# A change to a kernel

A Trainium2 kernel in Tile. Each change is traced through the code before it is run; then its result is given, and at the end why.

## The inputs

From the reference program:

~~~python
D_MODEL = 1024
BATCH = 1
SEQ = 1024
DEPTH = 1
D_MIX = D_MODEL
ATT_WIDTH = D_MIX // 2
SSD_WIDTH = D_MIX - ATT_WIDTH
HEAD_DIM = 64
N_Q_HEADS = ATT_WIDTH // HEAD_DIM
N_KV_HEADS = 2
Q_PER_KV = N_Q_HEADS // N_KV_HEADS
ROPE_AXIS_DIM = HEAD_DIM // 2
ROPE_THETA = 10000.0
Q_BLOCK = 128
GRID_W = 64
SSD_HEAD_DIM = 64
SSD_HEADS = SSD_WIDTH // SSD_HEAD_DIM
SSD_GROUPS = 2
HEADS_PER_GROUP = SSD_HEADS // SSD_GROUPS
D_STATE = 128
CONV_WIDTH = 5
CONV_CH = SSD_WIDTH + 2 * SSD_GROUPS * D_STATE
CHUNK = 128
N_DIRS = 2
D_FF = 2816
PLE_DIM = 256
N_NORMS = 4
ALPHA = (2.0 * DEPTH) ** 0.25
BETA = (8.0 * DEPTH) ** -0.25
SPLIT_SIZES = [N_Q_HEADS * HEAD_DIM, N_KV_HEADS * HEAD_DIM, N_KV_HEADS * HEAD_DIM,
               SSD_WIDTH, SSD_WIDTH, SSD_GROUPS * D_STATE, SSD_GROUPS * D_STATE,
               N_DIRS * SSD_HEADS]
IN_PROJ_WIDTH = sum(SPLIT_SIZES)
SPLIT_POINTS = [int(v) for v in np.cumsum(SPLIT_SIZES)[:-1]]
LN_EPS = 1e-5
RMS_EPS = 1e-6
~~~

The reference program's inputs, by name, type and shape:

~~~text
x: float32 [1, 1024, 1024]
p: float32 [1, 1, 1024, 256]
ln_g: float32 [1, 4, 1024]
ln_b: float32 [1, 4, 1024]
ffn1_w_in: float32 [1, 1024, 5632]
ffn1_w_out: float32 [1, 2816, 1024]
w_in: float32 [1, 1024, 2320]
q_norm: float32 [1, 64]
k_norm: float32 [1, 64]
conv_w: float32 [1, 5, 1024]
conv_b: float32 [1, 1024]
dt_bias: float32 [1, 2, 8]
a_log: float32 [1, 2, 8]
d_skip: float32 [1, 8]
ssd_norm: float32 [1, 512]
w_out: float32 [1, 1024, 1024]
ffn2_w_in: float32 [1, 1024, 5632]
ffn2_w_out: float32 [1, 2816, 1024]
ple_w: float32 [1, 256, 1024]
ple_gate_w: float32 [1, 1024, 1024]
ple_gate_b: float32 [1, 1024]
~~~

## The kernel

This version passes the check below. Parts that the changes do not touch are left out, as marked.

~~~python
import math
from contextlib import ExitStack, contextmanager
import numpy as np
import concourse.bass as bass
import concourse.tile as tile
from concourse import mybir
F32 = mybir.dt.float32
F32R = mybir.dt.float32r
BF16 = mybir.dt.bfloat16
AF = mybir.ActivationFunctionType
ALU = mybir.AluOpType
AX = mybir.AxisListType
PSUM = bass.MemoryType.PSUM
DRAM = bass.MemoryType.DRAM
P = 128
S = 1024
D = 1024
NT = S // P
# ... lines 19 to 26 stand in the diff
SSDH = 8
ALPHA = 2.0 ** 0.25
LN_EPS = 1e-5
RMS_EPS = 1e-6
NEG = -1e30
class Layer:
    def __init__(self, ctx, tc, I, out):
        self.ctx, self.tc, self.nc, self.I, self.out = ctx, tc, tc.nc, I, out
        self.const = ctx.enter_context(tc.tile_pool(name="const", bufs=1))
        self.big = ctx.enter_context(tc.tile_pool(name="big", bufs=2, space=PSUM))
        self.sm = ctx.enter_context(tc.tile_pool(name="sm", bufs=4, space=PSUM))
        self.dram = ctx.enter_context(tc.tile_pool(name="dram", bufs=1, space=DRAM))
        self.small = ctx.enter_context(tc.tile_pool(name="small", bufs=4))
        self.xp = ctx.enter_context(tc.tile_pool(name="xp", bufs=1))
# ... lines 41 to 45 left out
    def psb(self):
        return self.big.tile([P, 1024], F32, name="big")
    def pss(self):
        return self.sm.tile([P, 512], F32, name="sm")
    @contextmanager
    def in_order(self, *engines):
        cur = self.nc.cur_bb
        traced = cur.bb.instructions
        last = traced[-1]
# ... lines 55 to 58 left out
        before = {}
# ... lines 60 to 64 left out
    def last(self, engine):
        traced = self.nc.cur_bb.bb.instructions
        return next(i for i in reversed(traced) if i.engine == engine)
    def behind(self, engine):
        return self.tc.issue_after(self.last(engine))
    def lo(self, out, full, hi, eng=None):
        (eng or self.nc.vector).tensor_tensor(out=out, in0=full, in1=hi.bitcast(F32), op=ALU.subtract)
    def open_ring(self, ctx, n):
        self.ring = ctx.enter_context(self.tc.tile_pool(name="ring", bufs=n, side="right"))
    def open_raw(self, ctx, n):
        self.rp = ctx.enter_context(self.tc.tile_pool(name="rawp", bufs=n, side="right"))
    def raw(self, src, n=1024):
# ... lines 77 to 79 left out
    def split(self, src, n=512, pool=None, eng=None):
        return self.split_into((pool or self.ring).tile([P, 2, 512], F32R, name="blk"), src, n, eng)
    def split_into(self, b, src, n=512, eng=None):
        self.nc.scalar.copy(out=b[:, 0, :n], in_=src)
        self.lo(b[:, 1, :n], src, b[:, 0, :n], eng)
        return b
    def wload(self, src, pool=None):
        r = self.raw(src)
        return [self.split(r[:, i * 512:(i + 1) * 512], pool=pool) for i in range(2)]
    def mm3(self, ps, pairs):
        n = 3 * len(pairs)
        i = 0
        for (ah, al), (bh, bl) in pairs:
            for a, b in ((ah, bl), (al, bh), (ah, bh)):
                self.nc.tensor.matmul(ps, lhsT=a, rhs=b, start=(i == 0), stop=(i == n - 1))
                i += 1
    def newton(self, r, v, n):
        V = self.nc.vector
        t = self.small.tile([P, 16], F32, name="rs_t")[:, :n]
        V.tensor_tensor(out=t, in0=r, in1=r, op=ALU.mult)
        V.tensor_tensor(out=t, in0=t, in1=v, op=ALU.mult)
        V.tensor_scalar(out=t, in0=t, scalar1=-0.5, scalar2=1.5, op0=ALU.mult, op1=ALU.add)
        V.tensor_tensor(out=r, in0=r, in1=t, op=ALU.mult)
# ... lines 103 to 105 left out
    def unit(self, h, u):
        return [self.xp.tile([P, 4, 512], F32R, name=f"x{'hl'[j]}{h}{u}") for j in range(2)]
    def new_xT(self):
        return [[self.unit(h, u) for u in range(2)] for h in range(2)]
    def tok(self, xT, t, ks=range(KD)):
        h, c = t // 4, slice((t % 4) * P, (t % 4 + 1) * P)
        return [tuple(x[:, k % 4, c] for x in xT[h][k // 4]) for k in ks]
    def load_ln(self, i, pool, names=("ln_g", "ln_b")):
        nc = self.nc
        g, b = (pool.tile([P, D], F32, name=n) for n in names)
        nc.sync.dma_start(out=g, in_=self.I["ln_g"][i:i + 1, :].broadcast_to([P, D]))
        nc.sync.dma_start(out=b, in_=self.I["ln_b"][i:i + 1, :].broadcast_to([P, D]))
        return g, b
    def ln_stats(self, a, size=512):
        nc = self.nc
        n = D // size
        st = self.small.tile([P, 4, 6], F32, name="ln_st")[:, :n]
        for i in range(n):
            nc.vector.bn_stats(st[:, i], a[:, i * size:(i + 1) * size])
        k = self.small.tile([P, 8], F32, name="ln_k")
        nc.vector.bn_aggr(k[:, 0:2], st)
        return self.ln_root(a, k, k[:, 1:2], 1.0)
# ... lines 128 to 146 left out
        V = self.nc.vector
# ... lines 148 to 152 left out
        V.scalar_tensor_tensor(out=t, in0=r, scalar=h, in1=r, op0=ALU.mult, op1=ALU.mult)
        V.scalar_tensor_tensor(out=s, in0=t, scalar=1.5, in1=r, op0=ALU.add, op1=ALU.mult)
# ... lines 155 to 158 left out
    def to_xT(self, a, xT, t):
        nc = self.nc
        ps = self.psb().rearrange("p (k t) -> p k t", t=P)
# ... lines 162 to 164 left out
        for u in range(2):
            hi, lo = (x[:, :, c] for x in xT[t // 4][u])
            nc.scalar.copy(out=hi, in_=ps[:, u * 4:u * 4 + 4])
            self.lo(lo, ps[:, u * 4:u * 4 + 4], hi)
    def pop(self, n=1):
        for _ in range(n):
            if self.pend:
                self.pend.pop(0)()
    def put(self, X, name, k, c, src):
        hi, lo = X[name]
        self.nc.scalar.copy(out=hi[:, k, c], in_=src)
        self.lo(lo[:, k, c], src, hi[:, k, c])
    def turn_blocks(self, X, *blocks):
        ps = self.psb().rearrange("p (u k t) -> p u k t", u=2, t=P)
        for u, (_, _, src) in enumerate(blocks):
            for k in range(4):
                self.nc.tensor.transpose(out=ps[:, u, k], in_=src[:, k * P:(k + 1) * P], identity=self.ident)
        for u, (name, t, _) in enumerate(blocks):
            self.put(X, name, slice(0, 4), slice((t % 4) * P, (t % 4 + 1) * P), ps[:, u])
    def product(self, w, x):
        ps = self.pss()
        wv = w.rearrange("p l (k c) -> p l k c", c=P)
        self.mm3(ps, [((wv[:, 0, k], wv[:, 1, k]), (x[0][:, k], x[1][:, k])) for k in range(4)])
        return ps
    def mixed_sums(self, g, u, tmp, G):
        a11, a12, a21, a22 = g[:, :512], g[:, 512:], u[:, :512], u[:, 512:]
        s1, s2, s3, s4 = (tmp.tile([P, 512], F32, name=f"s{i + 1}") for i in range(4))
        G.tensor_tensor(out=s1, in0=a21, in1=a22, op=ALU.add)
        G.tensor_tensor(out=s2, in0=s1, in1=a11, op=ALU.subtract)
        G.tensor_tensor(out=s3, in0=a11, in1=a21, op=ALU.subtract)
        G.tensor_tensor(out=s4, in0=a12, in1=s2, op=ALU.subtract)
        return s2, s1, s3, a22, s4
    def gate_blocks(self, g):
        return [self.split(g[:, i * 512:(i + 1) * 512]) for i in range(2)]
    def ffn_first(self, X, tmp, sg, g, between=None, mid=None, end=None):
# ... lines 200 to 204 left out
        for i, b in enumerate(("B11", "B21")):
            p.append(self.product(w[i], X[b]))
            for work in (mid, end)[i:i + 1]:
                if work:
                    work()
        self.nc.scalar.copy(out=p1, in_=p[0])
        self.nc.vector.tensor_tensor(out=sg[:, :512], in0=p1, in1=p[1], op=ALU.add)
        return p1, sg
# ... lines 213 to 219 stand in the diff
            for dst, src in made:
                nc.sync.dma_start(out=dst, in_=src)
            made.clear()
        def load(q):
            w1, w2 = (pool.tile([P, D], F32, name=n) for n in ("wr1", "wr2"))
            nc.sync.dma_start(out=w1, in_=wo[2 * q])
# ... lines 226 to 238 stand in the diff
            if n % 2:
# ... lines 240 to 261 stand in the diff
                return t
            if f % 2 == 0:
                put(0, h[:, lo])
                put(6, combine("h3", h[:, lo], h[:, hi]))
                even.append(h)
            else:
                e = even.pop()
                put(1, h[:, lo])
                put(3, h[:, hi])
                s1 = combine("h1", e[:, hi], h[:, hi], ALU.add)
                s2 = combine("h2", s1, e[:, lo])
# ... lines 273 to 279 stand in the diff
        b2, b1, b3, b22, b4 = blocks
        u2, u3, p5 = (tmp.tile([P, 512], F32, name=name) for name in ("u2", "u3", "p5"))
        V.tensor_tensor(out=u2, in0=p1, in1=self.product(b2, X["T2"]), op=ALU.add)
        if between:
            between()
        A.copy(out=p5, in_=self.product(b1, X["T1"]))
        V.tensor_tensor(out=u3, in0=u2, in1=self.product(b3, X["T3"]), op=ALU.add)
        G.tensor_tensor(out=u2, in0=u2, in1=p5, op=ALU.add)
        G.tensor_tensor(out=p5, in0=u3, in1=p5, op=ALU.add)
        V.tensor_tensor(out=u3, in0=u3, in1=self.product(b22, X["T4"]), op=ALU.add)
        V.tensor_tensor(out=sg[:, 512:], in0=u2, in1=self.product(b4, X["B22"]), op=ALU.add)
        A.activation(out=sg, in_=sg, func=AF.Silu)
        V.tensor_tensor(out=sg[:, :512], in0=sg[:, :512], in1=u3, op=ALU.mult)
        V.tensor_tensor(out=sg[:, 512:], in0=sg[:, 512:], in1=p5, op=ALU.mult)
        to(sg)
    def ffn_h(self, X, wi, tmp, store, pre=(), done=0, aside=None, mark=None):
        def first(f):
            g, u = self.raw(wi[f, 0]), self.raw(wi[f, 1])
            p1, sg = pre[f] if f < len(pre) else self.ffn_first(X, tmp, tmp.tile([P, S], F32, name="sg"), g)
            return (g, u, tmp), p1, sg
        prev = mixed = None
        for f in range(done, NF + 1):
            s = first(f) if f < NF else None
            if f == done and mark:
                with self.tc.issue_after(mark):
                    mixed = self.mixed_sums(*s[0], self.nc.vector)
            self.pop(2)
# ... lines 307 to 404 stand in the diff
        acc = [pools[t // 4].tile([P, D], F32, name=f"acc{i}_{t}") for t in range(NT)]
        def load(t0, m):
            for t in range(t0, t0 + 4):
# ... lines 408 to 442 stand in the diff
        def norm(n):
            while count["ln"] < min(n, NT):
                t = count["ln"]
                self.ln_apply(*stats[t], lnp)
                if after:
                    after(t, acc[t])
                count["ln"] += 1
# ... lines 450 to 464 stand in the diff
    def begin(self, pool, tmp, spare):
        nc, I = self.nc, self.I
        V, A = nc.vector, nc.scalar
        self.eD = self.dram.tile([NT, P, D], F32, name="eD")
        a = slice(0, 512)
        first = [pool.tile([P, 4, 512], F32, name=f"xET4{j}") for j in "hl"]
        first = [t[:, k] for t in first for k in range(4)]
        todo, kept = [], []
        def loaded(src):
            r, b = first.pop(0), self.ring.tile([P, 2, 512], F32R, name="blk")
            nc.sync.dma_start(out=r, in_=src)
            todo.append((b, r))
            return b
        def ple_unit(i, t, n):
            c = slice((t % 4) * P, (t % 4 + 1) * P)
            o = self.pss()
            self.mm3(o, [((pT[t // 4][k][:, 0, c], pT[t // 4][k][:, 1, c]), (we[n][k][:, 0], we[n][k][:, 1])) for k in range(2)])
            e = tmp.tile([P, 512], F32, name=("u2", "u3", "p5", "p1", "p1", "p1")[i % 6])
            kept.append((self.eD[t][:, n * 512:(n + 1) * 512], e))
# ... lines 484 to 498 left out
        for load in (load_e, load_p):
# ... lines 500 to 502 left out
        raws = []
        for k in range(4):
            for src in (I["xT"][:, k], I["xT"][:, k + 4]):
# ... lines 506 to 510 left out
                else:
                    raws.append([tmp.tile([P, 512], F32, name=n) for n in ("h1", "h2")])
# ... lines 513 to 521 left out
        X = dict(zip(("B11", "B21", "T1", "B22"), sum(self.new_xT(), [])))
        for n in ("T2", "T3", "T4"):
            X[n] = [pool.tile([P, 4, 512], F32R, name=f"xE{n}{j}") for j in "hl"]
# ... lines 525 to 529 left out
        def left(f, i):
# ... lines 531 to 547 left out
        units = [(t, n) for u in range(2) for n in range(2) for t in range(u * 4, u * 4 + 4)]
        for i, ((t, n), work) in enumerate(zip(units, beside)):
# ... lines 550 to 552 left out
        work = []
# ... lines 554 to 580 left out
    def in_proj(self, c, xT):
        nc, tc, I = self.nc, self.tc, self.I
        vpool = c.enter_context(tc.tile_pool(name="qkv", bufs=1))
        V = vpool.tile([P, NT, NKV, 2, HD], F32R, name="V")
# ... lines 585 to 591 left out
        with ExitStack() as c2:
            self.xn_pool, wk = (c2.enter_context(tc.tile_pool(name=n, bufs=2)) for n in ("xturn", "xwork"))
# ... lines 594 to 607 left out
        ps = self.pss()
# ... lines 609 to 617 left out
        ps = self.pss()
# ... lines 619 to 624 left out
    def qkv_part(self, c, xT):
        nc, tc, I = self.nc, self.tc, self.I
        Q, K, V = self.qkv
        tabs = c.enter_context(tc.tile_pool(name="tabs", bufs=1))
        wk = c.enter_context(tc.tile_pool(name="qwork", bufs=2))
# ... lines 630 to 635 left out
        def tables(nm, scale):
            w = self.bcast(tabs, f"w_{nm}", f"{nm}n", HD)
            ws = self.bcast(tabs, f"ws_{nm}", f"{nm}ns", HD)
            T1 = tabs.tile([P, NT, HD], F32, name="T1")
            T2 = tabs.tile([P, NT, HD], F32, name="T2")
# ... lines 641 to 643 left out
        def norm(ps, nh):
            v = ps.rearrange("p (h d) -> p h d", d=HD)
            sq = wk.tile([P, nh, HD], F32, name="sq")
            nc.scalar.activation(out=sq, in_=v, func=AF.Square)
            ss = self.small.tile([P, 16], F32, name="ss")[:, :nh]
            nc.vector.reduce_sum(ss, sq, axis=AX.X)
            nc.vector.tensor_scalar(out=ss, in0=ss, scalar1=1.0 / HD, scalar2=RMS_EPS, op0=ALU.mult, op1=ALU.add)
            r = self.small.tile([P, 16], F32, name="qr")[:, :nh]
            nc.gpsimd.tensor_tensor(out=r, in0=ss, in1=self.mhalf[:, :nh], op=ALU.pow)
            return v, nh, sq, ss, r
# ... lines 654 to 675 left out
        def kv_back(t, st):
# ... lines 677 to 679 left out
            def turn():
                pt = self.pss().rearrange("p (g j t) -> p g j t", g=NKV, j=2)
                for g in range(NKV):
                    for j in range(2):
                        nc.tensor.transpose(out=pt[:, g, j], in_=kd[:, g, j].rearrange("p a d -> p (a d)").bitcast(F32), identity=self.ident)
                nc.scalar.copy(out=K[:, :, :, t * P:(t + 1) * P], in_=pt)
# ... lines 686 to 689 left out
        def q_back(t, st):
# ... lines 691 to 693 left out
            def turn():
                pt = self.psb().rearrange("p (h t) -> p h t", t=P)
                qv = qs.bitcast(F32)
                for hh in range(NQ):
                    nc.tensor.transpose(out=pt[:, hh], in_=qv[:, hh].rearrange("p a d -> p (a d)"), identity=self.ident)
                nc.scalar.copy(out=Q[:, :, t * P:(t + 1) * P], in_=pt)
# ... lines 700 to 702 left out
        def step(t, ps, front, back):
            if len(late) > 1 or not front:
                late.pop(0)()
            st = front(t, ps) if front else None
            if los:
                self.lo(*los.pop())
            if backs:
                los.append(backs.pop()())
            if front:
                backs.append(lambda: back(t, st))
# ... lines 713 to 732 left out
        ps = self.psb()
# ... lines 734 to 738 left out
    def xbc_part(self, c, wk, xT, prep):
        nc, tc, I = self.nc, self.tc, self.I
        tabs = c.enter_context(tc.tile_pool(name="xtab", bufs=1))
# ... lines 742 to 754 left out
        for j in range(8):
# ... lines 756 to 760 left out
            else:
# ... lines 762 to 769 left out
                conv(j, a, p1, 512, 512, 512, S, True)
                conv(j, a, p0, 0, 512, 512, S, False)
# ... lines 772 to 776 left out
            if j < 6:
                xn = self.xn_pool.tile([P, NT, P], F32, name="xn_t")
                def turn(half, a=a, xn=xn, j=j):
                    pt = self.pss().rearrange("p (c t) -> p c t", t=P)
                    for q in range(4):
                        cc = half * 4 + q
                        nc.tensor.transpose(out=pt[:, q], in_=a[:, cc * P:(cc + 1) * P], identity=self.ident)
                    nc.scalar.copy(out=xn[:, half * 4:half * 4 + 4], in_=pt)
                    if half:
                        nc.sync.dma_start(out=self.xbn[:, :, j * P:(j + 1) * P].rearrange("c t d -> t c d"), in_=xn)
                self.pend += [lambda t=turn: t(0), lambda t=turn: t(1)]
    def z_part(self, c, xT, turn, between):
        nc, tc = self.nc, self.tc
# ... lines 790 to 799 stand in the diff
            nc.sync.dma_start(out=self.zd[t], in_=z)
    def ssd_prep(self, wk):
        nc, tc, I = self.nc, self.tc, self.I
        V = nc.vector
        N16 = NT * 16
        def tmp(nm, dt=F32):
# ... lines 806 to 808 left out
        V.tensor_scalar(out=m, in0=x, scalar1=-1.0, scalar2=None, op0=ALU.mult)
        V.tensor_tensor(out=u, in0=m, in1=x, op=ALU.max)
        nc.scalar.activation(out=u, in_=u, func=AF.Exp, scale=-1.0)
        V.tensor_scalar(out=den, in0=u, scalar1=2.0, scalar2=None, op0=ALU.add)
        V.reciprocal(den, den)
        V.tensor_tensor(out=z, in0=u, in1=den, op=ALU.mult)
        V.tensor_tensor(out=z2, in0=z, in1=z, op=ALU.mult)
        V.tensor_scalar(out=p, in0=z2, scalar1=1.0 / 19, scalar2=None, op0=ALU.mult)
        for d in (17, 15, 13, 11, 9, 7, 5, 3):
            V.scalar_tensor_tensor(out=p, in0=p, scalar=1.0 / d, in1=z2, op0=ALU.add, op1=ALU.mult)
        V.scalar_tensor_tensor(out=p, in0=p, scalar=1.0, in1=z, op0=ALU.add, op1=ALU.mult)
        V.tensor_scalar(out=m, in0=x, scalar1=0.0, scalar2=None, op0=ALU.max)
        V.scalar_tensor_tensor(out=x, in0=p, scalar=2.0, in1=m, op0=ALU.mult, op1=ALU.add)
        A = self.bcast(wk, "pa", "a_log", 16)
# ... lines 823 to 833 left out
        ps = self.pss()
# ... lines 835 to 851 left out
        V.tensor_tensor(out=self.sdt, in0=self.sdt, in1=self.dt, op=ALU.mult)
# ... lines 853 to 859 left out
        nc.scalar.copy(out=FT[0], in_=pr[0:64, 0:256].rearrange("p (d l) -> p d l", d=2))
        V.tensor_tensor(out=FT[1], in0=FT[0], in1=pl[0:64, 0:256].rearrange("p (d l) -> p d l", d=2), op=ALU.subtract)
        for w in range(2):
            parts = wk.tile([64, 3, 2, P], BF16, name="Fparts")
# ... lines 864 to 869 left out
    def attention(self, c, mixT):
        nc, tc = self.nc, self.tc
        Q, K, V = self.qkv
# ... lines 873 to 875 left out
        units = [(qh, hp, hh) for qh in range(2) for hp in range(NQ // 2) for hh in range(2)]
# ... lines 877 to 900 left out
        def turn(i):
            qh, hp, hh = units[i // 4]
            qt = i % 4
            pth, ptl = st[qh, hp, hh]
            pr = st.pop(i)
            los = []
            for half in range(2):
                pt = self.pss().rearrange("p (k t) -> p k t", t=P)
                for k in range(4):
                    kk = half * 4 + k
                    nc.tensor.transpose(out=pt[:, k], in_=pr[:, kk * P:(kk + 1) * P], identity=self.ident)
                hi = pth[:, half * 4:half * 4 + 4, qt * P:(qt + 1) * P]
                nc.scalar.copy(out=hi, in_=pt)
                los.append((ptl[:, half * 4:half * 4 + 4, qt * P:(qt + 1) * P], pt, hi))
            return los
# ... lines 916 to 939 left out
        def normalise():
# ... lines 941 to 943 left out
            R = self.pss()
# ... lines 945 to 947 left out
            hi, lo = (x[:, hp] for x in mixT[qh][0])
# ... lines 949 to 994 left out
        new = pool.tile([P, 512], F32, name="state")
# ... lines 996 to 1004 left out
    def ssd_tables(self, pool):
        nc, I, V = self.nc, self.I, self.nc.vector
# ... lines 1007 to 1020 left out
        for n in range(2):
            hs = slice(4 * n, 4 * n + 4)
# ... lines 1023 to 1035 left out
        V = nc.vector
# ... lines 1037 to 1097 left out
    def ssd_left(self, c, loaded, late, mixT, fillers):
        nc, tc = self.nc, self.tc
        V = nc.vector
# ... lines 1101 to 1104 left out
        def load(ch):
            if ch > 3:
                loaded[ch] = self.chunk(ch)
            y = two.tile([P, 512], F32, name="y2", bufs=4)
            nc.sync.dma_start(out=y, in_=self.yd[ch])
            zs = late.tile([P, 512], F32, name="zs")
            nc.sync.dma_start(out=zs, in_=self.zd[ch])
            rest[ch] = zs, y
        def turn(ch, y):
            pt = self.pss().rearrange("p (k t) -> p k t", t=P)
            for k in range(4):
                nc.tensor.transpose(out=pt[:, k], in_=y[:, k * P:(k + 1) * P], identity=self.ident)
            hi, lo = (x[:, :, (ch % 4) * P:(ch % 4 + 1) * P] for x in mixT[ch // 4][1])
            nc.scalar.copy(out=hi, in_=pt)
            self.lo(lo, pt, hi)
        st = None
        load(0)
        waiting = []
        for ch in range(NT):
# ... lines 1124 to 1142 left out
            waiting.append((ch, y))
            fillers[ch]()
            if len(waiting) > 2:
                turn(*waiting.pop(0))
        for w, filler in zip(waiting, fillers[NT:]):
            filler()
            turn(*w)
    def out_proj(self, t, half, wm, mixT, a):
        nc = self.nc
        for n in range(2):
            m = slice(n * 512, (n + 1) * 512)
            ps = self.pss()
            self.mm3(ps, [(x, (w[n][:, 0], w[n][:, 1])) for x, w in zip(self.tok(mixT, t, range(half * 4, half * 4 + 4)), wm)])
            nc.vector.scalar_tensor_tensor(out=a[:, m], in0=ps, scalar=1.0 / ALPHA, in1=a[:, m], op0=ALU.mult, op1=ALU.add)
    def gate(self, c, xT, turn, acc, wg, lnp):
        nc, tc, I = self.nc, self.tc, self.I
        wk = c.enter_context(tc.tile_pool(name="gwork", bufs=2))
        one = c.enter_context(tc.tile_pool(name="gone", bufs=1))
        gb = self.bcast(one, "gb", "ple_gate_b", D)
        for k in range(4):
            wg += self.wload(I["wg"][1, k])
        waiting = []
# ... lines 1165 to 1171 stand in the diff
                n = start // 512
# ... lines 1173 to 1179 stand in the diff
                nc.vector.tensor_tensor(out=s, in0=s, in1=e[:, m], op=ALU.mult)
                nc.vector.scalar_tensor_tensor(out=acc[t][:, m], in0=s, scalar=1.0 / ALPHA, in1=acc[t][:, m], op0=ALU.mult, op1=ALU.add)
            stats = self.ln_stats(acc[t], blocks[-1][1])
            if waiting:
                waiting.pop()()
            def apply(t=t, stats=stats):
                o = self.out[t * P:(t + 1) * P, :]
                self.ln_apply(*stats, lnp, 2 if t == NT - 1 else 1)
                for m in (slice(0, 512), slice(512, 1024)):
                    nc.sync.dma_start(out=o[:, m], in_=acc[t][:, m])
            waiting.append(apply)
        waiting.pop()()
    def dump(self, name, ap):
        if name in self.I.get("_dbg", {}):
            self.nc.sync.dma_start(out=self.I["_dbg"][name], in_=ap)
    def ffn_work(self, c, i, n=2):
# ... lines 1196 to 1198 left out
        class Work:
            def more(self):
                self.rest = c.enter_context(tc.tile_pool(name=f"fx{i}", bufs=1))
            def all(self):
                self.left = c.enter_context(tc.tile_pool(name=f"fl{i}", bufs=1))
            def tile(self, shape, dt, name):
                if name == "sg":
                    return out.tile(shape, dt, name=name)
                if name in ("h1", "h2"):
                    return self.left.tile(shape, dt, name=name)
                if name in ("u2", "u3", "p5", "h3"):
                    return self.rest.tile(shape, dt, name=name)
                return one.tile(shape, dt, name=name, bufs=n if name == "p1" else 1)
        return Work()
    def run(self):
        nc, tc, I = self.nc, self.tc, self.I
        stop = I.get("_stop", 99)
        pad = self.ctx.enter_context(tc.tile_pool(name="pad", bufs=1, side="right"))
        nc.gpsimd.memset(pad.tile([P, 8], F32, name="pad"), 0.0)
        wctx = ExitStack()
        self.open_ring(wctx, 10)
        rctx = ExitStack()
        self.open_raw(rctx, 5)
        y0 = self.dram.tile([NT, P, D], F32, name="y0")
        with ExitStack() as c:
            pool = c.enter_context(tc.tile_pool(name="xE", bufs=1))
# ... lines 1225 to 1231 stand in the diff
            mark = self.last(mybir.EngineType.DVE)
            self.ffn_rest(X, tmp, lambda h: store(0, h), blocks0, *pre[0], G=nc.vector)
            self.ffn_h(X, I["wi1"], tmp, store, pre, 1, steps, mark)
        with ExitStack() as c:
            rctx.close()
            def after(t, a):
# ... lines 1238 to 1244 stand in the diff
        if stop == 1:
            wctx.close()
            return
        self.open_raw(rctx, 2)
        dctx = ExitStack()
        self.decays = dctx.enter_context(tc.tile_pool(name="decays", bufs=1))
        tables = dctx.enter_context(tc.tile_pool(name="srows", bufs=1))
        with ExitStack() as c:
            self.in_proj(c, xT)
# ... lines 1254 to 1257 left out
            for n in ("xh01", "xl01"):
                r = self.xp.tile([P, 4, 512], F32, name=n).rearrange("p (a b) c -> p a (b c)", b=2)
                for i in range(2):
                    nc.sync.dma_start(out=r[:, i], in_=I["wm"][len(early)])
                    early.append(r[:, i])
            mixT = [[self.unit(h, 0)] for h in range(2)]
# ... lines 1264 to 1268 left out
        y2 = self.dram.tile([NT, P, D], F32, name="y2")
        self.yd = self.dram.tile([NT, P, 512], F32, name="yd")
        wm = [[], []]
        def weights(half):
# ... lines 1273 to 1295 left out
        lp = lctx.enter_context(tc.tile_pool(name="lnp1", bufs=1, side="right"))
        self.open_raw(rctx, 2)
        lnp = self.load_ln(1, lp)
        acc = {}
        junk = []
        def resident(t):
            acc[t] = ap.tile([P, D], F32, name="acc1")
# ... lines 1303 to 1305 left out
        def mixed(t):
            if t < 3:
                acc[t] = ap.tile([P, D], F32, name="acc1")
# ... lines 1309 to 1311 left out
            if t < 3 or t == NT - 1:
                stats = self.ln_stats(a)
            else:
                stats = self.ln_stats_act(a, junk[t % 2] if junk else lp.tile([P, 512], F32, name="xt2"))
# ... lines 1316 to 1327 left out
        with ExitStack() as xc:
            pool = xc.enter_context(tc.tile_pool(name="xE", bufs=1))
            X = {n: [pool.tile([P, 4, 512], F32R, name=f"xE{n}{j}") for j in "hl"] for n in ("T1", "T2", "T3")}
            X["B11"], X["B21"], X["B22"] = self.unit(0, 0), self.unit(0, 1), self.unit(1, 0)
            V = nc.vector
            lo, hi = slice(0, 512), slice(512, 1024)
            tmp = self.ffn_work(xc, 1, 3)
            junk.extend(tmp.tile([P, 512], F32, name=n) for n in ("s3", "s4"))
            def w(i, j, to=None):
                r = self.ring.tile([P, 1024], F32, name="blk") if to is None else to
# ... lines 1338 to 1343 left out
            def plain(t):
                self.turn_blocks(X, ("B11", t, acc[t][:, lo]), ("B21", t, acc[t][:, hi]))
# ... lines 1346 to 1379 left out
            X["T4"] = self.unit(1, 1)
            pre = []
            def last_ln():
                with self.behind(mybir.EngineType.Activation), self.behind(mybir.EngineType.DVE):
                    apply7()
            pre.append(self.ffn_first(X, tmp, sgs[0], g0))
            pre.append(self.ffn_first(X, tmp, sgs[1], sgs[1], between=last_ln))
            w2 = self.gate_blocks(sgs[2])
            s6, s7 = Sums(6), Sums(7)
            with self.in_order(mybir.EngineType.Activation, mybir.EngineType.DVE):
                for step in (s6.outer, s6.second, s6.turn12, s7.outer, s6.fourth, s6.turn34, s7.second):
                    step()
                left = self.mixed_sums(g0, u0, tmp, V)
                blocks0 = []
                def mid():
                    s7.turn12()
                    blocks0.extend(self.split(b) for b in left[:2])
                pre.append(self.ffn_first(X, tmp, sgs[2], w2, mid=mid, end=s7.turn34))
                s7.fourth()
# ... lines 1399 to 1405 stand in the diff
            tmp.all()
            _, wT, steps = self.right_sums(xc, 1, I["wo2"])
# ... lines 1408 to 1414 stand in the diff
def layer_kernel(tc, I, out):
    with ExitStack() as ctx:
        layer = Layer(ctx, tc, I, out)
        with layer.in_order(mybir.EngineType.PE):
            layer.run()
def host_arrays(inputs):
    f = {k: np.asarray(v, np.float32) if np.asarray(v).dtype == np.float32 else np.asarray(v) for k, v in inputs.items()}
    c = np.ascontiguousarray
    A = {}
    x = f["x"][0]
    A["x"] = c(x)
    A["xT"] = c(x.T.reshape(KD, P, S).transpose(1, 0, 2))
    A["pT"] = c(f["p"][0, 0].T.reshape(2, P, S).transpose(1, 0, 2))
    A["ln_g"] = c(f["ln_g"][0])
    A["ln_b"] = c(f["ln_b"][0])
    for i in (1, 2):
        w = f[f"ffn{i}_w_in"][0]
        A[f"wi{i}"] = c(w.reshape(KD, P, 2, NF, P).transpose(3, 2, 1, 0, 4).reshape(NF, 2, P, KD * P))
        A[f"wo{i}"] = c(f[f"ffn{i}_w_out"][0].reshape(NF, P, D))
# ... lines 1434 to 1482 left out
def kernel(**inputs):
# ... lines 1484 to 1486 left out
    arrays, I = {}, {}
    for name, a in host_arrays(inputs).items():
        arrays[f"in_{name}_dram"] = a
        I[name] = nc.dram_tensor(f"in_{name}_dram", a.shape, mybir.dt.from_np(a.dtype), kind="ExternalInput").ap()
# ... lines 1491 to 1495 left out
~~~

## The check

Each version is built for the chip and then run in the instruction-level simulator with its race detector on. The run must end, and the outputs must be finite and agree with the reference within bounds. A version can fail by a data race, a semaphore race, a deadlock, NaN or inf, wrong values, a read of memory that it has not written, or a refusal by the build. The simulator fills memory that was never written with NaN and refuses most reads of bytes that still belong to an earlier tile. Tile gives a tile its slot at its first write; tiles of one tag take their slots in the order in which the code first writes them, while other ready work may be reordered; a deadlock over slots is found when the kernel is built.

## Change 1, to the kernel above

~~~diff
--- before.py
+++ after.py
@@ -19,8 +19,7 @@
 KD = D // P
 DFF = 2816
 NF = DFF // P
-NS = 16
-GRP = 8
+NP = NF // 2
 HD = 64
 NQ = 8
 NKV = 2
@@ -213,7 +212,7 @@
     def right_sums(self, c, i, wo):
         nc, V = self.nc, self.nc.vector
         pool = c.enter_context(self.tc.tile_pool(name=f"wsum{i}", bufs=1))
-        to = self.dram.tile([NS // GRP, 4, P, GRP // 2, 512], F32, name=f"wT{i}")
+        to = [self.dram.tile([4, P, 512], F32, name=f"wT{i}_{q}") for q in range(NP)]
         lo, hi = slice(0, 512), slice(512, 1024)
         made = []
         def store():
@@ -226,13 +225,12 @@
             nc.sync.dma_start(out=w2, in_=wo[2 * q + 1])
             return w1, w2, pool.tile([P, 512], F32, name="wt2")
         def sums(q, w1, w2, t):
-            g, j = divmod(q, GRP // 2)
             V.tensor_tensor(out=w1[:, lo], in0=w1[:, hi], in1=w1[:, lo], op=ALU.subtract)
             V.tensor_tensor(out=t, in0=w2[:, hi], in1=w1[:, lo], op=ALU.subtract)
             V.tensor_tensor(out=w1[:, hi], in0=w2[:, hi], in1=w1[:, hi], op=ALU.subtract)
             V.tensor_tensor(out=w2[:, lo], in0=w2[:, lo], in1=t, op=ALU.subtract)
             for k, src in enumerate((w1[:, lo], t, w1[:, hi], w2[:, lo])):
-                made.append((to[g, k, :, j], src))
+                made.append((to[q][k], src))
         tiles = {}
         def step(n):
             q = n // 2
@@ -240,22 +238,17 @@
                 return sums(q, *tiles[q])
             with self.behind(mybir.EngineType.SP):
                 store()
-                if q < NS // 2:
+                if q < NP:
                     tiles[q] = load(q)
-        return pool, to, [lambda n=n: step(n) for n in range(NS + 1)]
+        return pool, to, [lambda n=n: step(n) for n in range(2 * NP + 1)]
     def left_factors(self, i, tmp):
         nc, V = self.nc, self.nc.vector
-        hS = self.dram.tile([NS // GRP, 7, P, GRP // 2, 512], F32, name=f"hS{i}")
-        hD = self.dram.tile([NF - NS, P, S], F32, name=f"hD{i}")
+        hS = [self.dram.tile([7, P, 512], F32, name=f"hS{i}_{j}") for j in range(NP)]
         lo, hi = slice(0, 512), slice(512, 1024)
         even = []
         def store(f, h):
-            if f >= NS:
-                nc.sync.dma_start(out=hD[f - NS], in_=h)
-                return
-            g, j = divmod(f // 2, GRP // 2)
             def put(k, src):
-                nc.sync.dma_start(out=hS[g, k, :, j], in_=src)
+                nc.sync.dma_start(out=hS[f // 2][k], in_=src)
             def combine(name, a, b, op=ALU.subtract):
                 t = tmp.tile([P, 512], F32, name=name)
                 V.tensor_tensor(out=t, in0=a, in1=b, op=op)
@@ -273,7 +266,7 @@
                 put(4, s1)
                 put(2, s2)
                 put(5, combine("h3", h[:, lo], s2))
-        return hS, hD, store
+        return hS, store
     def ffn_rest(self, X, tmp, to, blocks, p1, sg, between=None, G=None):
         nc = self.nc
         V, G, A = nc.vector, G or nc.gpsimd, nc.scalar
@@ -307,98 +300,92 @@
             if prev:
                 left = mixed if f == done + 1 and mark else self.mixed_sums(*prev[0], self.nc.gpsimd)
                 self.ffn_rest(X, tmp, lambda h: store(f - 1, h), [self.split(b) for b in left], *prev[1:])
-            if f >= 4 and aside:
+            for _ in range(0 if f < 4 or not aside else 2 if f % 4 == 0 and f > 4 else 1):
                 aside.pop(0)()
             prev = s
-    def ffn_out(self, t, hs, ws, acc):
-        c = slice((t % 4) * P, (t % 4 + 1) * P)
-        for n in range(2):
-            ps = self.pss()
-            self.mm3(ps, [((h[t // 4][:, 0, c], h[t // 4][:, 1, c]), (w[n][:, 0], w[n][:, 1])) for h, w in zip(hs, ws)])
-            a = acc[t][:, n * 512:(n + 1) * 512]
-            self.nc.vector.scalar_tensor_tensor(out=a, in0=ps, scalar=0.5 / ALPHA, in1=a, op0=ALU.mult, op1=ALU.add)
-    def pair(self):
+    def slot(self):
         names = [f"x{j}{h}{u}" for h in range(2) for u in range(2) for j in "hl"]
-        self.pairs = (getattr(self, "pairs", -1) + 1) % 8
-        return self.xp.tile([P, 4, 512], F32R, name=names[self.pairs]).rearrange("p (b l) c -> p b l c", l=2)
+        self.slots = (self.slots + 1) % 8
+        return self.xp.tile([P, 4, 512], F32R, name=names[self.slots])
     def ring_raw(self, src):
         r = self.ring.tile([P, 1024], F32, name="blk")
         self.nc.sync.dma_start(out=r, in_=src)
         return r
-    def ffn_strassen(self, c, hS, wo, wT, acc, load, during):
+    def ffn_strassen(self, c, hS, wo, wT, acc, load, hooks):
         nc = self.nc
         V, A = nc.vector, nc.scalar
-        M = {}
-        for i in (7, 5, 1, 6):
-            mp = c.enter_context(self.tc.tile_pool(name=f"macc{i}", bufs=1))
-            M[i] = [mp.tile([P, 2, 512], F32, name=f"M{i}{j}") for j in range(2)]
+        mp = c.enter_context(self.tc.tile_pool(name="macc", bufs=1))
         scale = 0.5 / ALPHA
         lo, hi = slice(0, 512), slice(512, 1024)
         C = {"11": (0, lo), "12": (0, hi), "21": (4, lo), "22": (4, hi)}
-        n = GRP // 2
-        def operand(src):
-            blocks = []
-            for u in range(n // 2):
-                r = self.ring.tile([P, 2, 512], F32, name="blk")
-                src(u, r)
-                b = self.pair()
-                A.copy(out=b[:, :, 0], in_=r)
-                V.tensor_tensor(out=b[:, :, 1], in0=r, in1=b[:, :, 0].bitcast(F32), op=ALU.subtract)
-                blocks += [b[:, i] for i in range(2)]
-            return blocks
-        def summed(d):
-            return lambda u, r: nc.sync.dma_start(out=r, in_=d[:, 2 * u:2 * u + 2])
-        def plain(f, m):
-            def src(u, r):
-                for i in range(2):
-                    nc.sync.dma_start(out=r[:, i], in_=wo[f + 4 * u + 2 * i][:, m])
-            return src
-        def product(left, right, to, first):
-            L, R = operand(left), operand(right)
-            for jp in range(2):
-                ps = None if to in C else self.psb()
-                for q in range(2):
-                    o = self.pss() if to in C else ps[:, q * 512:(q + 1) * 512]
-                    c = slice((jp * 2 + q) * P, (jp * 2 + q + 1) * P)
-                    self.mm3(o, [((l[:, 0, c], l[:, 1, c]), (r[:, 0], r[:, 1])) for l, r in zip(L, R)])
-                    if to in C:
-                        t, m = C[to]
-                        a = acc[t + jp * 2 + q][:, m]
-                        V.scalar_tensor_tensor(out=a, in0=o, scalar=scale, in1=a, op0=ALU.mult, op1=ALU.add)
-                if to not in C:
-                    m = M[to][jp].rearrange("p q c -> p (q c)")
-                    if first:
-                        A.activation(out=m, in_=ps, func=AF.Identity, scale=scale)
-                    else:
-                        V.scalar_tensor_tensor(out=m, in0=ps, scalar=scale, in1=m, op0=ALU.mult, op1=ALU.add)
-            if during:
-                during.pop(0)()
-        def add_sums(i, k):
-            for j in range(2):
-                V.tensor_tensor(out=M[i][j], in0=M[i][j], in1=M[k][j], op=ALU.add)
-        def add(to, i, j):
+        M = {}
+        products = ((0, lambda j: wo[2 * j][:, lo], 1), (1, lambda j: wo[2 * j + 1][:, lo], "11"), (2, lambda j: wT[j][1], 6),
+                    (4, lambda j: wT[j][0], 5), (5, lambda j: wo[2 * j + 1][:, hi], "12"), (3, lambda j: wT[j][3], "21"), (6, lambda j: wT[j][2], 7))
+        raws, parts = {}, {}
+        def fetch(n):
+            (k, right, _), j = products[n // NP], n % NP
+            raws[n] = self.ring.tile([P, 2, 512], F32, name="blk")
+            nc.sync.dma_start(out=raws[n][:, 0], in_=hS[j][k])
+            nc.sync.dma_start(out=raws[n][:, 1], in_=right(j))
+        def split(n):
+            r = raws.pop(n)
+            b = parts[n] = self.slot().rearrange("p (b l) c -> p b l c", l=2)
+            A.copy(out=b[:, :, 0], in_=r)
+            self.lo(b[:, :, 1], r, b[:, :, 0])
+        def quarter(to, q):
             t, m = C[to]
-            a = acc[t + j][:, m]
-            V.tensor_tensor(out=a, in0=a, in1=M[i][j // 2][:, j % 2], op=ALU.add)
-        for g in range(NS // GRP):
-            first, last = g == 0, g == NS // GRP - 1
-            f = g * GRP
-            for k, right, to in ((0, plain(f, lo), 1), (1, plain(f + 1, lo), "11"), (2, summed(wT[g, 1]), 6), (3, summed(wT[g, 3]), "21"),
-                                 (4, summed(wT[g, 0]), 5), (5, plain(f + 1, hi), "12"), (6, summed(wT[g, 2]), 7)):
-                if first and to in C:
-                    with self.behind(mybir.EngineType.SP):
-                        load(*C[to])
-                if last and k == 6:
-                    add_sums(6, 1)
-                    add_sums(5, 6)
-                product(summed(hS[g, k]), right, to, first)
-            if first:
-                with self.behind(mybir.EngineType.SP):
-                    load(*C["22"])
-        add_sums(6, 7)
-        add_sums(7, 5)
-        return [lambda to=to, i=i, j=j: add(to, i, j) for k in ((("11", 1), ("12", 5)), (("21", 6), ("22", 7))) for j in range(4) for to, i in k]
-    def ffn_y(self, c, i, x, hS, hD, wo, wT, weights, after=None):
+            return acc[t + q][:, m]
+        def onto(out, ps, a):
+            V.scalar_tensor_tensor(out=out, in0=ps, scalar=scale, in1=a, op0=ALU.mult, op1=ALU.add)
+        def add(to, i, q):
+            a = quarter(to, q)
+            V.tensor_tensor(out=a, in0=a, in1=M[i][q], op=ALU.add)
+        def evict(to, q, ps):
+            if to == 1:
+                A.activation(out=M[1][q], in_=ps, func=AF.Identity, scale=scale)
+            elif to == 6:
+                onto(M[1][q], ps, M[1][q])
+            elif to == 5:
+                onto(M[5][q], ps, M[1][q])
+            else:
+                for to in (to,) if to in C else ("21", "22"):
+                    onto(quarter(to, q), ps, quarter(to, q))
+        def behind(to):
+            with self.behind(mybir.EngineType.SP):
+                load(*C[to])
+        adds = [[], [("11", 1)], [], [], [("12", 5), ("22", 5), ("21", 1)], [], []]
+        loads = {(0, 5): "11", (1, 5): "12", (2, 5): "21", (3, 1): "22"}
+        n, fetched, made = 0, 0, 0
+        for p, (_, _, to) in enumerate(products):
+            if p == 0 or p == 3:
+                i = 1 if p == 0 else 5
+                M[i] = [mp.tile([P, 512], F32, name=f"M{i}{q}") for q in range(4)]
+            ps = [self.pss() for _ in range(4)] if p % 2 == 0 else [b[:, q * 512:(q + 1) * 512] for b in (self.psb(), self.psb()) for q in range(2)]
+            todo = [(t, i, q) for t, i in adds[p] for q in range(4)]
+            for j in range(NP):
+                while fetched < min(n + 9, NP * len(products)):
+                    fetch(fetched)
+                    fetched += 1
+                while made < min(n + 6, NP * len(products)):
+                    split(made)
+                    made += 1
+                if (p, j) in loads:
+                    behind(loads[p, j])
+                for work in hooks.get((p, j), ()):
+                    work()
+                b = parts.pop(n)
+                for q in range(4):
+                    cut = slice(q * P, (q + 1) * P)
+                    for i, (x, y) in enumerate(((0, 1), (1, 0), (0, 0))):
+                        nc.tensor.matmul(ps[q], lhsT=b[:, 0, x, cut], rhs=b[:, 1, y], start=j == i == 0, stop=j == NP - 1 and i == 2)
+                if j >= 3:
+                    for _ in range(2):
+                        if todo:
+                            add(*todo.pop(0))
+                n += 1
+            for q in range(4):
+                evict(to, q, ps[q])
+    def ffn_y(self, c, i, x, hS, wo, wT, weights, after=None):
         tc = self.tc
         tp = c.enter_context(tc.tile_pool(name=f"ysum{i}", bufs=1))
         pools = [c.enter_context(tc.tile_pool(name=f"acc{i}{side}", bufs=1, side=side)) for side in ("right", "left")]
@@ -408,35 +395,11 @@
                 self.nc.sync.dma_start(out=acc[t][:, m], in_=x(t)[:, m])
         other = c.enter_context(tc.tile_pool(name=f"other{i}", bufs=8))
         blocks = []
-        self.pairs = -1
-        def halves(into, src):
+        self.slots = -1
+        def in_other(src):
             r = self.ring_raw(src)
-            return [into(r[:, k * 512:(k + 1) * 512], k) for k in range(2)]
-        def in_ring(src):
-            return halves(lambda s, k: self.split(s), src)
-        def in_x(src):
-            b = self.pair()
-            return halves(lambda s, k: self.split_into(b[:, k], s), src)
-        def in_other(src):
-            blocks.extend(halves(lambda s, k: self.split(s, pool=other), src))
-        def tail(fs):
-            return zip(*[(load(hD[f - NS]), load(wo[f])) for f, load in fs])
-        f = NS
-        with ExitStack() as c2:
-            during = [lambda: None] * 4 + sum(([lambda w=w: in_other(w), lambda: None] for w in weights), [lambda: None] * 2)
-            adds = self.ffn_strassen(c2, hS, wo, wT, acc, load, during)
-            hs, ws = tail([(f, in_x), (f + 1, in_x)])
-            for t in range(NT):
-                self.ffn_out(t, hs, ws, acc)
-                for a in adds[t * 2:t * 2 + 2]:
-                    a()
-        lnp = self.load_ln(i, tp, ("s1", "s2"))
-        self.rp = c.enter_context(tc.tile_pool(name=f"rawy{i}", bufs=2))
-        more = f + 2 < NF
-        if more:
-            hs, ws = tail([(f + 2, in_x), (f + 3, in_x), (f + 4, in_ring), (f + 5, in_ring)])
-        units = [(h, u) for h in range(2) for u in range(2)]
-        units = (units * 2)[(self.pairs + 1) % 8 // 2:]
+            blocks.extend(self.split(r[:, k * 512:(k + 1) * 512], pool=other) for k in range(2))
+        lnp = []
         new = []
         stats = []
         count = dict(ln=0, turn=0)
@@ -450,15 +413,23 @@
         def turn(n):
             while count["turn"] < min(n, NT):
                 t = count["turn"]
-                norm(t + 3)
+                norm(t + 1)
                 if t % 4 == 0:
-                    new.append([self.unit(*units.pop(0)) for u in range(2)])
+                    if t == 0:
+                        self.slots = (NP * 7 - 5) % 8
+                    new.append([[self.slot() for _ in "hl"] for u in range(2)])
                 self.to_xT(acc[t], new, t)
                 count["turn"] += 1
-        for t in range(NT):
-            if more:
-                self.ffn_out(t, hs, ws, acc)
-                turn(min(t - 2, 4))
+        hooks = {(2 + k // 2, 2 + 5 * (k % 2)): [lambda w=w: in_other(w)] for k, w in enumerate(weights)}
+        hooks[1, 7] = [lambda: lnp.extend(self.load_ln(i, tp, ("s1", "s2")))]
+        for t in range(4):
+            hooks[5, 2 + 2 * t] = [lambda t=t: stats.append(self.ln_stats(acc[t]))]
+            hooks[5, 3 + 2 * t] = [lambda t=t: norm(t + 1)]
+            hooks[6, NP - 4 + t] = [lambda t=t: turn(t + 1)]
+        with ExitStack() as c2:
+            self.ffn_strassen(c2, hS, wo, wT, acc, load, hooks)
+        self.rp = c.enter_context(tc.tile_pool(name=f"rawy{i}", bufs=2))
+        for t in range(4, NT):
             stats.append(self.ln_stats(acc[t]))
             norm(t)
         return acc, new, blocks, tp, turn
@@ -790,10 +761,9 @@
         wk = c.enter_context(tc.tile_pool(name="zwork", bufs=2))
         self.zd = self.dram.tile([NT, P, 512], F32, name="zd")
         for t in range(NT):
-            turn(4)
             ps = self.pss()
             self.mm3(ps, [(x, (w[:, 0], w[:, 1])) for x, w in zip(self.tok(xT, t), self.wz)])
-            turn(t + 5)
+            turn(t + 3)
             between(t)
             z = wk.tile([P, 512], F32, name="z")
             nc.scalar.activation(out=z, in_=ps, func=AF.Silu)
@@ -1165,7 +1135,6 @@
         for t in range(NT):
             e = wk.tile([P, D], F32, name="ge")
             nc.sync.dma_start(out=e, in_=self.eD[t])
-            turn(4)
             blocks = [(0, 512), (512, 512)] if t < NT - 1 else [(0, 512), (512, 256), (768, 256)]
             for b, (start, size) in enumerate(blocks):
                 m, cut = slice(start, start + size), slice(start % 512, start % 512 + size)
@@ -1173,7 +1142,7 @@
                 ps = self.pss()[:, :size]
                 self.mm3(ps, [(x, (w[:, 0, cut], w[:, 1, cut])) for x, w in zip(self.tok(xT, t), wg[n * 8:n * 8 + 8])])
                 if b == 1:
-                    turn(t + 5)
+                    turn(t + 4)
                 s = wk.tile([P, 512], F32, name="gs")[:, :size]
                 nc.vector.tensor_tensor(out=s, in0=ps, in1=gb[:, m], op=ALU.add)
                 nc.scalar.activation(out=s, in_=s, func=AF.Sigmoid)
@@ -1225,7 +1194,7 @@
             tmp = self.ffn_work(c, 0, 3)
             tmp.more()
             tmp.all()
-            hS, hD, store = self.left_factors(0, tmp)
+            hS, store = self.left_factors(0, tmp)
             wpool, wT, steps = self.right_sums(c, 0, I["wo1"])
             with self.in_order(mybir.EngineType.Activation, mybir.EngineType.DVE):
                 X, pre, blocks0 = self.begin(pool, tmp, wpool)
@@ -1238,7 +1207,7 @@
                 nc.sync.dma_start(out=y0[t], in_=a)
                 if stop == 1:
                     nc.sync.dma_start(out=self.out[t * P:(t + 1) * P, :], in_=a)
-            _, xT, self.wz, _, turn = self.ffn_y(c, 0, lambda t: I["x"][t * P:(t + 1) * P, :], hS, hD, I["wo1"], wT, [I["wz"][k] for k in range(4)], after)
+            _, xT, self.wz, _, turn = self.ffn_y(c, 0, lambda t: I["x"][t * P:(t + 1) * P, :], hS, I["wo1"], wT, [I["wz"][k] for k in range(4)], after)
             self.z_part(c, xT, turn, lambda t: self.q_weights() if t == 4 else None)
             self.pop(8)
         rctx.close()
@@ -1399,7 +1368,7 @@
                 blocks0.extend(self.split(b) for b in left[2:])
             lctx.close()
             tmp.more()
-            hS, hD, store = self.left_factors(1, tmp)
+            hS, store = self.left_factors(1, tmp)
             self.ffn_rest(X, tmp, lambda h: store(0, h), blocks0, *pre[0], between=last_sums)
             actx.close()
             self.open_raw(rctx, 4)
@@ -1408,7 +1377,7 @@
             self.ffn_h(X, I["wi2"], tmp, store, pre, 1, steps)
         with ExitStack() as c:
             rctx.close()
-            acc, xT, wg, tp, turn = self.ffn_y(c, 2, lambda t: y2[t], hS, hD, I["wo2"], wT, [I["wg"][0, k] for k in range(4)])
+            acc, xT, wg, tp, turn = self.ffn_y(c, 2, lambda t: y2[t], hS, I["wo2"], wT, [I["wg"][0, k] for k in range(4)])
             self.gate(c, xT, turn, acc, wg, self.load_ln(3, tp, ("s1", "s2")))
         rctx.close()
         wctx.close()
~~~

### Trace

1. Hunks in order.
 - Constants: `NS`, `GRP` go, `NP = NF // 2` = 11 arrives.
 - `right_sums`: `to` becomes 11 DRAM tiles `[4, P, 512]`; 23 steps instead of 17.
 - `left_factors`: `hS` becomes 11 DRAM tiles `[7, P, 512]`; `hD` goes.
 - `ffn_h`: `aside` is popped once or twice per trip.
 - `ffn_out` and `pair` go; `slot` hands out the eight `xp` tags.
 - `ffn_strassen`: seven products, each accumulated over 11 pairs into four PSUM banks; pool `macc` holds eight 2 KiB tiles.
 - `ffn_y`: statistics, norms, weight loads and transposes become `hooks` inside the products; the tags for the new `xT` come from `slot`.
 - `z_part`, `gate`: `turn(t + 3)` and `turn(t + 4)`; the leading `turn(4)` goes.
 - `run`: call sites lose `hD`.

2. Does every step of `right_sums` run? `ffn_h` trips run f = 1..22 with `done` 1, and `aside` pops from f = 4: 19 trips, with an extra pop at f = 8, 12, 16, 20, giving 23. The list has 2·11 + 1 = 23 entries. The last, n = 22, is even, so it calls `store()`, and `if q < NP` is false for q = 11. The counts agree.

3. Are the DRAM factors all written? `store(f, h)` puts indices 0..6 for pair `f // 2`: 0 and 6 on even f; 1, 3, 4, 2, 5 on odd f. f runs 0..21, so j is 0..10. `wT[q]` gets k = 0..3 from the unchanged sums. Reads use `hS[j][k]`, `wT[j][1]`, `[0]`, `[3]`, `[2]` with the same pairing of k as before. These are fully written.

4. Is the algebra kept? The old end gave C11 += M1, C12 += M1+M6+M5, C21 += M1+M6+M7, C22 += M1+M6+M5+M7, beside direct products into "11", "12", "21". Now `M[1]` = P1, then P1+P6 after p = 2, and `M[5]` = P5 + `M[1]` after p = 3. C11 takes `M[1]` during p = 1, before p = 2 changes it. In p = 4, C12 and C22 take `M[5]`, and C21 takes `M[1]`. P7 goes to `("21", "22")`. The sums match. The twelve adds of p = 4 need six trips; j = 3..10 gives eight. The loads at (0, 5), (1, 5), (2, 5), (3, 1) precede the first use of each quarter.

5. PSUM and accumulation flags. An even product takes four `pss` tiles, one bank each; an odd product takes two `psb` tiles of two banks and splits them at 512 columns. So each `ps[q]` owns a whole bank, and `start=j == i == 0` clears only its own bits, as the Trainium skill's PSUM page requires of groups open together. `stop` falls on j = 10, i = 2. No hook takes a `pss` tile in an even product; `turn` takes `psb` in p = 6, when the accumulators are `pss`.

6. Ring and split depth. `fetch` runs to n + 9 with ten ring buffers, and nine fetches at n = 0 fit. `split` runs to n + 6 over eight slots; at n = 0 it fills 0..5. Slot reuse: part m takes tag m % 8, since `self.slots = -1` and `slot` increments first. In a middle trip, n = 40, part 45 takes tag 5, last held by part 37, whose matmuls are already traced. That depth is sound.

7. Which tags does the new `xT` get at the end? The hook `hooks[6, NP - 4 + t]` fires at j = 7, 8, 9, 10, that is n = 73, 74, 75, 76, since n = 66 + j. All 77 splits are traced by n = 71. Parts 72..76 hold tags 0, 1, 2, 3, 4. Left alone, `self.slots` is 76 % 8 = 4 and the next tag is 5, whose part 69 is finished. But `turn` writes `self.slots = (NP * 7 - 5) % 8` = 72 % 8 = 0, so the four `slot()` calls return tags 1, 2, 3, 4: hi and lo for u = 0 in tags 1 and 2, for u = 1 in tags 3 and 4. Those are the tags of parts 73, 74, 75 and 76.

8. Is any of these parts still needed? The hooks run before `b = parts.pop(n)` and its matmuls. At n = 73 parts 73..76 are all unread. `xp` has `bufs=1`, so the copy to u = 0 waits for the matmuls of 73 and 74, and the copy to u = 1 waits for 75 and 76.

9. Can TensorE reach those matmuls? `layer_kernel` wraps the run in `layer.in_order(mybir.EngineType.PE)`; part of its body is left out, but its name and use set TensorE's trace order. That order is: transposes of t = 0, matmuls 73, transposes of t = 1, matmuls 74, transposes of t = 2, matmuls 75, transposes of t = 3, matmuls 76. Each `to_xT` takes one `psb` tile, and `big` has `bufs=2`. The t = 0 and t = 1 transposes take both. The t = 2 transposes need the t = 0 tile released.

10. The release needs `nc.scalar.copy(out=hi, in_=ps[:, u * 4:u * 4 + 4])` and the low part for u = 1. Their targets are tags 3 and 4, which need matmuls 75 and 76. Matmuls 75 stand behind the t = 2 transposes on TensorE. So: t = 2 transposes → release of the first `psb` → copy into tag 3 → matmuls 75 → t = 2 transposes. The cycle contains no schedule choice except the PE order.

11. Could `psb` be spared elsewhere? The t = 1 tile writes the same u = 1 tags, so it is held as well, and no third buffer exists. Product 5's two `psb` tiles were evicted before p = 6 and do not help.

12. Remaining places. In `z_part`, tile 4 needs `turn(5)`, made at t = 2, and tile 7 needs `turn(8)`, made at t = 5. In `gate`, tile 4 needs `turn(5)` at t = 1 and tile 7 needs `turn(8)` at t = 4; both precede their matmuls. The gate's `s1`, `s2` reuse the old `lnp` tags while `ln_apply` of t = 7 is traced only at t = 4, after gate's first `apply`. Whether that closes depends on the left-out `ln_apply`. `macc` shrinks from 32 KiB to 16 KiB per partition, so space is eased there.

13. Weighing: the arithmetic, flags and DRAM traffic hold up. The reset of `self.slots` hands the turned blocks the four tags still owed to TensorE, and with two `psb` buffers this closes a slot cycle in the first `ffn_y`. It is met on every schedule that keeps TensorE's order, and should be found when the kernel is built. The gate's `lnp` overlap is later and only possible. The forecast is a deadlock.

Verdict before the run: it deadlocks (chance of passing: 10 in 100).

### Result

The version deadlocked.

~~~text
DeadlockException: Deadlock detected!
Tile T1_6411 (needed by I-6413, InstTensorScalarPtr from kernel.py::613) is waiting for a slot of tag 'T1' (without tag= or offset=, a tile's tag is its name) of pool 'tabs' (bufs=1); all of that tag's slots are held by T1_5911.
Tile T2_6412 (needed by I-6414, InstTensorScalarPtr from kernel.py::613) is waiting for a slot of tag 'T2' (without tag= or offset=, a tile's tag is its name) of pool 'tabs' (bufs=1); all of that tag's slots are held by T2_5912.
Tile big_5440 (needed by I-5441, InstMatmult from kernel.py::162) is waiting for a slot of tag 'big' (without tag= or offset=, a tile's tag is its name) of pool 'big' (bufs=2); all of that tag's slots are held by big_5390, big_5415.
Tile xh01_7594 (needed by I-7595, InstDMACopy from kernel.py::1230) is waiting for a slot of tag 'xh01' (without tag= or offset=, a tile's tag is its name) of pool 'xp' (bufs=1); all of that tag's slots are held by xh01_5387.
Tile xl01_5388 (needed by I-5401, InstTensorCopy from kernel.py::166) is waiting for a slot of tag 'xl01' (without tag= or offset=, a tile's tag is its name) of pool 'xp' (bufs=1); all of that tag's slots are held by xl01_5344.
If the tiles on a line above must be live at the same time, raise bufs= for their tag or give some of them another tag.
  line 1461, in kernel: with tile.TileContext(nc, schedule_with_timeline_sim=True) as tc:
~~~

## Trying a fix

Steps 7 to 10 found this. `xl01_5388` is tag 3, the high part for u = 1, and `xl01_5344` is part 75, still owed to TensorE; `big_5390` and `big_5415` are the two held `psb` tiles and `big_5440` the third. Without the reset, `slot` gives tags 5, 6, 7, 0, last held by parts 69 to 72, all used already.

~~~diff
--- before.py
+++ after.py
@@ -416,6 +416,4 @@
                 norm(t + 1)
                 if t % 4 == 0:
-                    if t == 0:
-                        self.slots = (NP * 7 - 5) % 8
                     new.append([[self.slot() for _ in "hl"] for u in range(2)])
                 self.to_xT(acc[t], new, t)
~~~

At n = 73 the counter stands at 4, so the first four tiles wait only for matmuls 69 to 72, which precede the transposes. The second four take tags 1 to 4 after the last product. No tile is added. The remaining risk is the one of step 12: the last norm of the second `ffn_y` is traced after the first applies of `gate`, which would close a cycle if the left-out `ln_apply` takes tiles. A pass is more likely. Chance of passing: 80 in 100.

The patched version passed the check.

The run confirms that deleting the reset cures the fault for the check; the patched version was not run on a chip. It adds no order and gives up nothing the change set out to do: the hooks still turn four tiles inside the last product. The forecast's doubt about `ln_apply` taking tiles was a guess at left-out lines; this passing run shows no such cycle. The printed code shows no other place to mend.

## Why change 1 failed

The rule, from `bufs=1` and the deadlock message, is that a tile waits for the release of its tag's holder. That wait alone does no harm: `xh01_5387`, the low part for u = 0, took its slot although the matmuls of part 74 stand behind the t = 0 transposes. It closes into a cycle when something ahead of the holder's reader on TensorE needs what the waiting copy must first release. Here the t = 2 transposes stand ahead of matmuls 75 and need a `psb` buffer that is freed only after the copy into `xl01_5388`.

Before the change, `units = (units * 2)[(self.pairs + 1) % 8 // 2:]` started the new units just after the last pair handed out, so their tags were not the ones still being read.

On a chip. The build stops while the instructions are being ordered, so no program exists and nothing reaches a chip.

The trace in hindsight. The forecast before the run was right. Steps 7 to 10 decided it, and they hold.

Step 9 takes TensorE's order from `in_order`, whose body is partly left out; the reported wait fits it. Step 12 left open the gate's reuse of `s1` and `s2`, resting on the left-out `ln_apply`; the patched version keeps those lines and passed.

To carry over. When a new tile takes a tag whose operand is still unread, as after a rotating counter is reset by hand, list which part holds each tag handed out next and where its last reader is traced. A reader traced after the first write to the new tile is not a fault by itself. It deadlocks if that reader, or an instruction ahead of it on an in-order engine, waits in turn for the new tile's write, for example through a PSUM buffer which that write must release.
